# A change to a kernel

A Trainium2 kernel in raw Bass. Each change is traced through the code before it is run; then its result is given, and at the end why.

## The inputs

From the reference program:

~~~python
D_MODEL = 1024
BATCH = 1
SEQ = 1024
DEPTH = 1
GRID_W = 64
CTX_LEN = 256
D_SSD = D_MODEL
SSD_HEADDIM = 64
SSD_HEADS = D_SSD // SSD_HEADDIM
SSD_GROUPS = 4
SSD_HEADS_PER_GROUP = SSD_HEADS // SSD_GROUPS
SSD_STATE = 128
CONV_W = 5
CHUNK = 128
CONV_DIM = D_SSD + 2 * SSD_GROUPS * SSD_STATE
D_FOURIER = D_MODEL // 2
FOURIER_GROUPS = 4
FOURIER_CH = D_FOURIER // FOURIER_GROUPS
D_MIX = D_SSD + D_FOURIER
D_PROJ = D_SSD + CONV_DIM + 2 * SSD_HEADS + D_FOURIER
N_EXPERT_GROUPS = 4
EXPERTS_PER_GROUP = 8
N_EXPERTS = N_EXPERT_GROUPS * EXPERTS_PER_GROUP
TOP_K_INNER = 2
D_EXPERT = D_MODEL // 2
EXPERT_BLOCK = 128
EPS = 1e-6
SSM_WIDTH = D_MODEL // 2
SSM_GROUP_CH = 16
SSM_GROUPS = SSM_WIDTH // SSM_GROUP_CH
SSM_STATE = 64
SGU_WIDTH = D_MODEL // 2
SGU_HEADS = 8
SGU_HEAD_DIM = SGU_WIDTH // SGU_HEADS
SGU_CHUNK = 128
IN_WIDTH = SSM_WIDTH + 2 * SGU_WIDTH
N_GROUPS = 4
N_EXPERTS_2 = N_GROUPS * EXPERTS_PER_GROUP
TOP_K = 2
D_FF_EXPERT = D_MODEL // 2
def setup_inputs(seed=0):
    out = dict(first_inputs(seed))
    for name, value in second_inputs(seed + 1).items():
        if name != "x":
            out[name + "_2"] = value
    return out
def setup_inputs(seed=0):
    import zlib
    import numpy as np
    out = dict(_drawn_inputs(seed))
    spreads = {}
    factors = {}
    for name, (base, spread) in spreads.items():
        noise = np.random.default_rng([zlib.crc32(name.encode()), seed]).standard_normal(out[name].shape)
        drawn = base * np.exp(spread * noise) if base else spread * noise
        out[name] = jnp.asarray(drawn.astype(out[name].dtype))
    for name, factor in factors.items():
        out[name] = (out[name] * factor).astype(out[name].dtype)
    return out
~~~

## The kernel

This version passes the check below. Parts that the changes do not touch are left out, as marked.

~~~python
from contextlib import ExitStack
import concourse.bass as bass
from concourse import mybir
P = 128
D = 1024
SEQ = 1024
T = SEQ // P
J = D // P
N_EXPERTS = 32
SB = 64
PAIR = P + SB
NPAIR = 32
# ... lines 13 to 29 left out
def moe_phase(nc, tag, x_in, mod, norm_w, w_rg, b_rg, w_re, b_re, w_gate, w_up, w_down, final_w, x_out, yrows, pool_dma):
# ... lines 31 to 36 left out
    NE, NG = w_gate.shape[0], w_re.shape[0]
# ... lines 38 to 41 left out
    with ExitStack() as ctx:
# ... lines 43 to 55 left out
        with ExitStack() as c2:
# ... lines 57 to 89 left out
            sg = sb2("sg", [P, T])
# ... lines 91 to 142 left out
                def _(sp):
                    for t in range(T):
                        sp.dma_start(X[:, t, :], x_t[t]).then_inc(s_x[t], 16)
                    for t in range(T):
                        sp.wait_ge(s_xs, t + 1)
                        sp.dma_start(xr_t[t], xs[:, t, :]).then_inc(s_st, 16)
                    sp.wait_ge(s_blk, 1)
                    sp.dma_start(blk_dram.rearrange("o (i k) -> (o i) k", k=4), ids[0:NPAIR, :]).then_inc(s_st, 16)
                    sp.wait_ge(s_blk, 2)
                    sp.dma_start(slot_tok.rearrange("(a b) o -> a (b o)", b=SB), tab[:, :]).then_inc(s_st, 16)
                    sp.wait_ge(s_st, 16 * (T + 2))
# ... lines 154 to 229 left out
                    def link(ins):
                        n[0] += 1
                        ins.then_inc(s_d, 1)
                        v.wait_ge(s_d, n[0])
# ... lines 234 to 358 left out
        with ExitStack() as c2:
# ... lines 360 to 366 left out
            s_row = sem("row")
# ... lines 368 to 373 left out
            s_out = sem("out")
# ... lines 375 to 377 left out
                def _(pool):
                    for t in range(T):
                        if t >= GA:
                            pool.wait_ge(s_cm, t - GA + 1)
                        pool.indirect_dma_start(ya[:, t, :], None, yrows,
                                                bass.IndirectOffsetOnAxis(ap=pos1[:, t:t + 1], axis=0)).then_inc(s_ga[t % GA], 16)
                        pool.indirect_dma_start(yc[:, t, :], None, yrows,
                                                bass.IndirectOffsetOnAxis(ap=pos2[:, t:t + 1], axis=0)).then_inc(s_ga[t % GA], 16)
# ... lines 386 to 388 left out
                    def link(ins):
                        n[0] += 1
                        ins.then_inc(s_v, 1)
                        v.wait_ge(s_v, n[0])
# ... lines 393 to 411 left out
                def _(act):
                    for t in range(T + 1):
                        if t < T:
                            act.wait_ge(s_ga[t % GA], 32 * (t // GA + 1))
                            nc.scalar.activation(ya[:, t, :], ya[:, t, :], ACT.Copy, scale=gate1[:, t:t + 1]).then_inc(s_a, 1)
                        if t >= 1:
                            u = t - 1
                            act.wait_ge(s_cm, u + 1)
                            if u > 0:
                                act.wait_ge(s_q, u)
                            nc.scalar.activation(junk[:, :], X[:, u, :], ACT.Square, accum_out=ss[:, u:t]).then_inc(s_q, 1)
                            act.wait_ge(s_k, u + 1)
                            nc.scalar.activation(rstd[:, u:t], ss[:, u:t], ACT.Sqrt).then_inc(s_sd, 1)
                @block.sync
                def _(sp):
                    sp.dma_start(g2row[:, :], mod[5 * D:6 * D].partition_broadcast(P)).then_inc(s_row, 16)
                    sp.dma_start(frow[:, :], final_w.partition_broadcast(P)).then_inc(s_row, 16)
                    for t in range(T):
                        sp.wait_ge(s_f, t + 1)
                        sp.dma_start(out_t[t], X[:, t, :]).then_inc(s_out, 16)
                    sp.wait_ge(s_out, 16 * T)
def expert_pairs(nc, tag, weights, xr_dram, slot_tok, blk_dram, yrows, ident, s_idx, s_xb, sem):
    w_gate, w_up, w_down = weights
    NE, NF = w_gate.shape[0], w_gate.shape[2]
    JF = NF // P
    HF = NF // 2
    WF = J // 2 * NF
    assert WF == JF // 2 * D and D == 2 * NF
    with ExitStack() as ctx:
# ... lines 441 to 444 left out
        w_a = [sb(f"wa{p}", [P, WF]) for p in range(6)]
        w_b = [sb(f"wb{p}", [P, WF]) for p in range(6)]
# ... lines 447 to 473 left out
        with nc.Block() as block:
            @block.sync
            def _(sp):
                n = pairs(sp)
                sp.sem_inc(s_used, 12)
                with sp.Fori(0, n) as i:
# ... lines 480 to 487 left out
                    for p in (4, 5):
                        sp.wait_ge(s_used, 12 * i + p + 5)
                        sp.dma_start(w_a[p][:, :], piece(e_a, p)).then_inc(s_wa[p], 16)
                    for p in (4, 5):
                        sp.wait_ge(s_used, 12 * i + p + 7)
                        sp.dma_start(w_b[p][:, :], piece(e_b, p)).then_inc(s_wb[p], 16)
# ... lines 494 to 654 left out
class Chain:
    def __init__(self, engine, semaphore):
        self.engine, self.semaphore, self.n = engine, semaphore, 0
    def __call__(self, ins):
        self.n += 1
        ins.then_inc(self.semaphore, 1)
        self.engine.wait_ge(self.semaphore, self.n)
NQ4, CG = 4, 32
def mod_phase(nc, rows, w, b, out):
    G3 = out.shape[1] // 512 // NQ4
    n_r = len(rows)
    R = 6
    with ExitStack() as ctx:
        cs = ctx.enter_context(nc.sbuf_tensor("mod_c", [P, n_r, J], F32))
        sg = ctx.enter_context(nc.sbuf_tensor("mod_s", [P, n_r, J], F32))
        row = ctx.enter_context(nc.sbuf_tensor("mod_r", [P, G3, 512], F32))
        ring = ctx.enter_context(nc.sbuf_tensor("mod_ring", [P, R, NQ4, 512], F32))
        acc = ctx.enter_context(nc.psum_tensor("mod_acc", [P, G3, 512], F32))
        s_w = [ctx.enter_context(nc.semaphore(f"mod_w{r}")) for r in range(R)]
        s_c, s_b, s_silu, s_mm, s_row, s_out = (ctx.enter_context(nc.semaphore(f"mod_{k}"))
                                                for k in ("c", "b", "silu", "mm", "row", "out"))
        steps = [(g, j) for g in range(G3) for j in range(J)]
        w_v = w.rearrange("(p j) n -> p j n", j=J)
        with nc.Block() as block:
            @block.sync
            def _(sp):
                for i, (g, j) in enumerate(steps):
                    if i >= R:
                        sp.wait_ge(s_mm, i - R + 1)
                    sp.dma_start(ring[:, i % R, :, :].rearrange("p q n -> p (q n)"),
                                 w_v[:, j, g * NQ4 * 512:(g + 1) * NQ4 * 512]).then_inc(s_w[i % R], 16)
            @block.scalar
            def _(act):
                for r, src in enumerate(rows):
                    act.dma_start(cs[:, r, :], src.rearrange("(p j) -> p j", j=J)).then_inc(s_c, 16)
                b_v = b.rearrange("(g q n) -> q g n", q=NQ4, n=512)
                for q in range(NQ4):
                    act.dma_start(row[q * CG:q * CG + n_r, :, :], b_v[q].partition_broadcast(n_r)).then_inc(s_b, 16)
                act.wait_ge(s_c, 16 * n_r)
                nc.scalar.activation(sg[:, :, :], cs[:, :, :], ACT.Silu).then_inc(s_silu, 1)
                act.wait_ge(s_row, NQ4 * G3)
                o_v = out.rearrange("r (g q n) -> q r g n", q=NQ4, n=512)
                for q in range(NQ4):
                    act.dma_start(o_v[q], row[q * CG:q * CG + n_r, :, :]).then_inc(s_out, 16)
                act.wait_ge(s_out, 16 * NQ4)
            @block.tensor
            def _(pe):
                pe.wait_ge(s_silu, 1)
                for i, (g, j) in enumerate(steps):
                    pe.wait_ge(s_w[i % R], 16 * (i // R + 1))
                    for q in range(NQ4):
                        last = nc.tensor.matmul(acc[q * CG:q * CG + n_r, g, :], sg[:, :, j], ring[:, i % R, q, :],
                                                start=(j == 0), stop=(j == J - 1))
                    last.then_inc(s_mm, 1)
            @block.vector
            def _(v):
                v.wait_ge(s_b, 16 * NQ4)
                for g in range(G3):
                    v.wait_ge(s_mm, J * (g + 1))
# ... lines 714 to 739 stand in the diff
        for k, (_, w, _, out) in enumerate(parts):
            n = w.shape[1] // 512 // NQ4
            o_v = out.rearrange("r (g q n) -> q r g n", q=NQ4, n=512)
            for q in range(NQ4):
                sp.dma_start(o_v[q], row[q * CG:q * CG + 1, n0:n0 + n, :]).then_inc(s_out, 16)
            n0 += n
        sp.wait_ge(s_out, 16 * NQ4 * len(parts))
    def silu(act):
        for k, part in enumerate(parts):
            act.dma_start(cs[:, k, :], part[0].rearrange("(p j) -> p j", j=J)).then_inc(s_c, 16)
        act.wait_ge(s_z, 1)
        n0 = 0
        for k, (_, w, b, _) in enumerate(parts):
            n = w.shape[1] // 512 // NQ4
            b_v = b.rearrange("(g q n) -> q g n", q=NQ4, n=512)
            for q in range(NQ4):
                act.dma_start(row[q * CG:q * CG + 1, n0:n0 + n, :], b_v[q:q + 1]).then_inc(s_b, 16)
            n0 += n
        act.wait_ge(s_c, 16 * len(parts))
        nc.scalar.activation(sg[:, :, :], cs[:, :, :], ACT.Silu).then_inc(s_silu, 1)
    def products(pe, first, last_step):
        for i in range(first, last_step):
            n, k, g, j = steps[i]
            if i == 0:
                pe.wait_ge(s_silu, 1)
            pe.wait_ge(s_w[i % R], 16 * (i // R + 1))
            if j == 0 and n >= 2:
                pe.wait_ge(s_row, n - 1)
            for q in range(NQ4):
                last = nc.tensor.matmul(acc[q * CG:q * CG + 1, n % 2, :], sg[:, k, j:j + 1], ring[:, i % R, q, :],
                                        start=(j == 0), stop=(j == J - 1))
            last.then_inc(s_mm, 1)
    def finish(v, n):
        if n == 0:
# ... lines 774 to 780 stand in the diff
TT = T + NC
C0 = SEQ + 4
OUTW = C0 + NC * P
PADW = OUTW + CW - 1
def mixer1_in(nc, x_t, c_t, mod, norm1, w_v, conv_w, conv_b, ssd_norm, dt_bias, a_log, ident, masks, cwb, bT, cT,
# ... lines 786 to 804 left out
    with ExitStack() as ctx:
        def sb(name, shape, dt_=F32):
            return ctx.enter_context(nc.sbuf_tensor(f"xp_{name}", shape, dt_))
        def sem(name):
            return ctx.enter_context(nc.semaphore(f"xp_{name}"))
# ... lines 810 to 815 left out
        to = sb("to", [P, 4, 4, P])
# ... lines 817 to 822 left out
        steps = sb("steps", [P, 8, TT, 2 * H])
        draw, mag, u, w1, c1, lg, dt, da = (steps[:, n] for n in range(8))
        zrow = steps[:, :, :, :].rearrange("p n t h -> p (n t h)")[:, 8 * TT * 2 * H - D:]
        assert 4 * TT * 2 * H >= D
# ... lines 827 to 834 left out
        acc = ctx.enter_context(nc.psum_tensor("xp_acc", [P, 4, 512], F32))
# ... lines 836 to 844 left out
        s_hi, s_lo, s_mm, s_ev, s_pad, s_cv, s_ch, s_xc, s_tq, s_te, s_link = (
# ... lines 846 to 850 left out
        with nc.Block() as block:
            @block.gpsimd
            def _(pool):
                nc.gpsimd.memset(ONE[:, :], 1.0).then_inc(s_one, 1)
                nc.gpsimd.memset(zrow, 0.0).then_inc(s_zr, 1)
                pool.wait_ge(s_one, 1)
                for tile, op, sign in ((ident, ALU.is_equal, 1), (LE_, ALU.is_ge, 1), (GT, ALU.is_gt, -1),
                                       (GE, ALU.is_ge, -1), (LT, ALU.is_gt, 1)):
                    nc.gpsimd.affine_select(out=tile[:, :], in_=ONE[:, :], compare_op=op, fill=0.0, base=0,
                                            pattern=[[sign, P]], channel_multiplier=-sign).then_inc(s_mask, 1)
# ... lines 861 to 904 left out
            def _(pe):
# ... lines 906 to 914 left out
                def product(n, g):
# ... lines 916 to 927 left out
                    last.then_inc(s_mm, 1)
# ... lines 929 to 988 left out
            def _(act):
# ... lines 990 to 993 left out
                def drain(n, g):
                    i, (a, w) = at[n, g], PARTS[g]
                    act.wait_ge(s_mm, i + 1)
# ... lines 997 to 1191 left out
def ssd_scan(nc, masks, ident, xs_dram, b_dram, bT, cT, eend, etot, acs, lnd, a_dram, d_skip, z_dram, y_dram, ssq):
# ... lines 1193 to 1204 left out
    R = 3
    with ExitStack() as ctx:
# ... lines 1207 to 1232 left out
        s_z = [sem(f"z{r}") for r in range(2)]
        s_yd = [sem(f"yd{r}") for r in range(2)]
        s_in, s_b, s_r, s_e, s_ea, s_sq, s_xe, s_h, s_cbm, s_gm, s_yo, s_y, s_cb, s_o, s_st, s_dg, s_q, s_v, s_qe = (
# ... lines 1236 to 1239 left out
        with nc.Block() as block:
            @block.sync
            def _(sp):
# ... lines 1243 to 1267 left out
                for k in range(NK):
# ... lines 1269 to 1271 left out
                    for r in range(2):
                        sp.dma_start(ea[r * HD:(r + 1) * HD, :, :],
                                     a_dram[q, c].rearrange("(m r) l -> r m l", r=2)[r].partition_broadcast(HD)).then_inc(s_b, 16)
# ... lines 1275 to 1277 left out
                    if k in nth:
# ... lines 1279 to 1281 left out
                        sp.dma_start(zb[:, n % 2, :, :], z_dram[:, :, tok(k)]).then_inc(s_z[n % 2], 16)
# ... lines 1283 to 1288 left out
            def _(pe):
# ... lines 1290 to 1297 left out
                def products(k):
# ... lines 1299 to 1350 left out
            def _(act):
# ... lines 1352 to 1373 left out
                for k in range(NK):
                    act.wait_ge(s_b, 32 * (k + 1))
# ... lines 1376 to 1385 left out
            def _(v):
# ... lines 1387 to 1427 left out
                for k in range(NK):
# ... lines 1429 to 1441 left out
                    if k in nth:
                        v.wait_ge(s_dg, k + 1)
                        n = nth[k]
                        v.wait_ge(s_z[n % 2], 16 * (n // 2 + 1))
# ... lines 1446 to 1454 left out
def fourier(nc, f_dram, fh, fl, w_four, dft, rot, mod_parts):
    C = 512
    with ExitStack() as ctx:
        def sb(name, shape):
            return ctx.enter_context(nc.sbuf_tensor(f"fo_{name}", shape, F32))
        def ps(name, shape):
            return ctx.enter_context(nc.psum_tensor(f"fo_{name}", shape, F32))
        def sem(name):
            return ctx.enter_context(nc.semaphore(f"fo_{name}"))
# ... lines 1464 to 1469 left out
        bb = sb("bb", [P, 2, T, C])
        p_w = ps("w", [P, G, 2, P])
        p_u = ps("u", [P, 2, G, 2, P])
        p_f = ps("f", [P, 2, G, P])
# ... lines 1474 to 1480 stand in the diff
                mod_clear(pool)
            @block.sync
            def _(sp):
                sp.dma_start(tab[:, :, :], dft).then_inc(s_in, 16)
                sp.dma_start(wf[:, :, :], w_four.rearrange("g c d -> c g d")).then_inc(s_in, 16)
                sp.dma_start(rt[:, :, :, :], rot).then_inc(s_in, 16)
                sp.dma_start(fT[:, :, :], f_dram).then_inc(s_f, 16)
                mod_load(sp)
                mod_store(sp)
            @block.tensor
            def _(pe):
# ... lines 1492 to 1495 left out
                last.then_inc(s_w, 1)
                pe.wait_ge(s_cw, 1)
                pe.wait_ge(s_f, 16)
                for t in range(T):
# ... lines 1500 to 1505 left out
                    mod_products(pe, t, t + 1)
                mod_products(pe, T, 3 * T)
                pe.wait_ge(s_g, 1)
                for k2 in range(T):
                    if k2 >= 2:
                        pe.wait_ge(s_ol, k2 - 1)
                    for g in range(G):
                        for a in range(2):
# ... lines 1514 to 1520 stand in the diff
                for t in range(T):
                    act.wait_ge(s_u, t + 1)
                    nc.scalar.activation(ab[:, 0, t, :].rearrange("p (g c) -> p g c", g=G), p_u[:, t % 2, :, 0, :], ACT.Copy).then_inc(s_ev, 1)
                    nc.scalar.activation(ab[:, 1, t, :].rearrange("p (g c) -> p g c", g=G), p_u[:, t % 2, :, 1, :], ACT.Copy,
                                         scale=-1.0).then_inc(s_ev, 1)
                for k2 in range(T):
                    act.wait_ge(s_o, k2 + 1)
                    nc.scalar.activation(fh[:, :, k2::T], p_f[:, k2 % 2, :, :], ACT.Copy).then_inc(s_oe, 1)
            @block.vector
            def _(v):
                link = Chain(v, s_v)
                v.wait_ge(s_w, 1)
# ... lines 1533 to 1546 left out
                mod_finish(v, 0)
# ... lines 1548 to 1562 left out
                mod_finish(v, 1)
# ... lines 1564 to 1569 left out
                link(last)
                nc.vector.tensor_copy(ab[:, re, :, :], bb[:, re, :, :])
                nc.vector.tensor_scalar(ab[:, im, :, :], bb[:, im, :, :], -1.0, None, ALU.mult).then_inc(s_g, 1)
                mod_finish(v, 2)
                for k2 in range(T):
# ... lines 1575 to 1583 stand in the diff
    s_hi, s_lo = (ctx.enter_context(nc.semaphore(f"{tag}_{k}")) for k in ("hi", "lo"))
# ... lines 1585 to 1595 stand in the diff
            nc.scalar.activation(high, value(u), ACT.Copy).then_inc(s_hi, 1)
    def vector(v):
        for u, (_, high, low) in enumerate(units):
            v.wait_ge(s_hi, u + 1)
            nc.vector.tensor_tensor(low, value(u), high.bitcast(F32), ALU.subtract).then_inc(s_lo, 1)
    return sync, scalar, vector, s_lo, raw
def mix_out(nc, tag, ph, pl, part, w_parts, x_rows, gate, out_rows, R=2):
    K = ph.shape[1]
    with ExitStack() as ctx:
        wh = ctx.enter_context(nc.sbuf_tensor(f"{tag}_wh", [P, K, D], F32R))
        wl = ctx.enter_context(nc.sbuf_tensor(f"{tag}_wl", [P, K, D], F32R))
        grow = ctx.enter_context(nc.sbuf_tensor(f"{tag}_grow", [P, D], F32))
        acc = ctx.enter_context(nc.psum_tensor(f"{tag}_acc", [P, 4, D], F32))
        s_g = ctx.enter_context(nc.semaphore(f"{tag}_sg"))
        s_x = [ctx.enter_context(nc.semaphore(f"{tag}_sx{r}")) for r in range(2)]
        s_mm, s_t, s_y = (ctx.enter_context(nc.semaphore(f"{tag}_{k}")) for k in ("mm", "st", "sy"))
        s_o = [ctx.enter_context(nc.semaphore(f"{tag}_so{r}")) for r in range(2)]
# ... lines 1613 to 1617 left out
        split_sync, split_scalar, split_vector, s_lo, xb = split_stream(nc, ctx, f"{tag}s", units, D, R)
        with nc.Block() as block:
            @block.sync
            def _(sp):
                split_sync(sp)
                sp.dma_start(grow[:, :], gate.partition_broadcast(P)).then_inc(s_g, 16)
                sp.wait_ge(s_lo, len(units))
                for t in range(T):
                    if t >= 2:
                        sp.wait_ge(s_o[t % 2], 16 * (t // 2))
                    sp.dma_start(xb[t % 2][:, :], x_rows(t)).then_inc(s_x[t % 2], 16)
            @block.tensor
            def _(pe):
                for tp in range(T // 2):
                    if tp >= 2:
                        pe.wait_ge(s_y, 2 * (tp - 1))
                    for k in range(K):
                        if tp == 0:
                            pe.wait_ge(s_lo, len(units) // K * (k + 1))
                        for t in (2 * tp, 2 * tp + 1):
                            x_h, x_l = ph[:, k, t * P:(t + 1) * P], pl[:, k, t * P:(t + 1) * P]
                            for c in range(2):
                                o, cs = acc[:, t % 4, c * 512:(c + 1) * 512], slice(c * 512, (c + 1) * 512)
                                nc.tensor.matmul(o, x_h, wh[:, k, cs], start=(k == 0), stop=False)
                                nc.tensor.matmul(o, x_h, wl[:, k, cs], start=False, stop=False)
                                last = nc.tensor.matmul(o, x_l, wh[:, k, cs], start=False, stop=(k == K - 1))
                    last.then_inc(s_mm, 1)
            @block.vector
            def _(v):
                split_vector(v)
                v.wait_ge(s_g, 16)
                for t in range(T):
                    v.wait_ge(s_mm, t // 2 + 1)
                    nc.vector.tensor_tensor(acc[:, t % 4, :], acc[:, t % 4, :], grow[:, :], ALU.mult).then_inc(s_t, 1)
                    v.wait_ge(s_t, t + 1)
                    v.wait_ge(s_x[t % 2], 16 * (t // 2 + 1))
                    nc.vector.tensor_tensor(xb[t % 2][:, :], acc[:, t % 4, :], xb[t % 2][:, :], ALU.add).then_inc(s_y, 1)
            @block.scalar
            def _(act):
                split_scalar(act)
                for t in range(T):
                    act.wait_ge(s_y, t + 1)
                    act.dma_start(out_rows(t), xb[t % 2][:, :]).then_inc(s_o[t % 2], 16)
                for r in range(2):
                    act.wait_ge(s_o[r], 16 * len(range(r, T, 2)))
def mixer1_out(nc, tag, fh, fl, y_dram, ssq, ncol, w_y, w_f, x_rows, gate, out_rows):
    KY, KF, R, TH, RX = J, G, 4, T // 2, 3
    K = KY + KF
    korder = list(range(KY, K)) + list(range(KY))
    with ExitStack() as ctx:
        def sb(name, shape, dt_=F32):
            return ctx.enter_context(nc.sbuf_tensor(f"{tag}_{name}", shape, dt_))
        def sem(name):
            return ctx.enter_context(nc.semaphore(f"{tag}_{name}"))
# ... lines 1672 to 1676 left out
        acc = ctx.enter_context(nc.psum_tensor(f"{tag}_acc", [P, TH, D], F32))
        s_raw = [sem(f"raw{r}") for r in range(R)]
        s_x, s_o = [sem(f"sx{r}") for r in range(RX)], [sem(f"so{r}") for r in range(RX)]
        s_g, s_sd, s_rs, s_sc, s_hi, s_lo, s_k, s_mm, s_t, s_y = (
            sem(k) for k in ("sg", "sd", "rs", "sc", "hi", "lo", "k", "mm", "st", "sy"))
# ... lines 1682 to 1698 left out
        with nc.Block() as block:
            @block.sync
            def _(sp):
                for u in range(len(units)):
                    if u >= R:
                        sp.wait_ge(s_lo, u - R + 1)
                    sp.dma_start(source(u)[1], source(u)[0]).then_inc(s_raw[u % R], 16)
                    if u == R:
                        sp.dma_start(grow[:, :], gate.partition_broadcast(P)).then_inc(s_g, 16)
                for t in range(T):
                    if t >= RX:
                        sp.wait_ge(s_o[t % RX], 16 * (t // RX))
                    sp.dma_start(xb[t % RX][:, :], x_rows(t)).then_inc(s_x[t % RX], 16)
            @block.tensor
            def _(pe):
                def step(t, k):
                    if k < KY:
                        tok = slice(t % TH * P, (t % TH + 1) * P)
                        x_h, x_l = yh[:, k, tok], yl[:, k, tok]
                    else:
                        x_h, x_l = fh[:, k - KY, t * P:(t + 1) * P], fl[:, k - KY, t * P:(t + 1) * P]
                    for c in range(2):
                        cs = slice(c * 512, (c + 1) * 512)
                        o = acc[:, t % TH, cs]
                        nc.tensor.matmul(o, x_h, wh[:, k, cs], start=(k == korder[0]), stop=False)
                        nc.tensor.matmul(o, x_h, wl[:, k, cs], start=False, stop=False)
                        last = nc.tensor.matmul(o, x_l, wh[:, k, cs], start=False, stop=(k == korder[-1]))
                    return last
# ... lines 1727 to 1731 left out
                for t in range(TH, T):
# ... lines 1733 to 1737 left out
                    last.then_inc(s_mm, 1)
# ... lines 1739 to 1760 left out
            def _(v):
# ... lines 1762 to 1789 left out
                for t in range(T):
                    if t < TH:
                        v.wait_ge(s_k, K)
                    else:
                        v.wait_ge(s_mm, t - TH + 1)
# ... lines 1795 to 1798 left out
def mixer1_phase(nc, x, ctx_in, mod, norm1, w_in, conv_w, conv_b, dt_bias, a_log, d_skip, ssd_norm, w_four, w_out,
# ... lines 1800 to 1808 left out
    with ExitStack() as top:
        ident = top.enter_context(nc.sbuf_tensor("x1_ident", [P, P], F32))
        ssq = top.enter_context(nc.sbuf_tensor("x1_ssq", [P, SEQ], F32))
        cwb = top.enter_context(nc.sbuf_tensor("x1_cwb", [P, (CW + 1) * 16 + J], F32))
        with ExitStack() as mid:
            def sb(name, shape):
                return mid.enter_context(nc.sbuf_tensor(f"x1_{name}", shape, F32))
# ... lines 1816 to 1821 left out
        fh, fl = (top.enter_context(nc.sbuf_tensor(f"x1_{n}", [P, G, SEQ], F32R)) for n in ("fh", "fl"))
        fourier(nc, f_dram, fh, fl, w_four, dft, rot, mod_parts)
        mixer1_out(nc, "x1o", fh, fl, y_dram, ssq, cwb[:, (CW + 1) * 16:], w_out[0:D, :].rearrange("(m p) n -> p m n", p=P),
                   w_out[D:D + G * P, :].rearrange("(g p) n -> p g n", p=P), lambda t: x_t[t], mod[0, 2 * D:3 * D], lambda t: out_t[t])
def store(nc, tag, src, dst):
    with nc.semaphore(f"{tag}_s") as s_st:
        with nc.Block() as block:
            @block.sync
            def _(sp):
                sp.dma_start(dst, src).then_inc(s_st, 16)
                sp.wait_ge(s_st, 16)
# ... lines 1833 to 1846 left out
M2 = W2 // P
SH, SHD = 8, 64
LN_EPS = 1e-5
TWO_PI = 6.283185307179586
CW1 = 6.28125
# ... lines 1852 to 1863 stand in the diff
        steps = [(m, h) for m in range(D // P) for h in range(2)]
        w_v = [w.rearrange("(m p) n -> p m n", p=P) for w in (w_a, w_b)]
        y_v = (ya_dram, yb_dram)
        def w_unit(n, k):
            return w_v[k][:, :, n * 512:(n + 1) * 512], wh[:, n, k, :, :], wl[:, n, k, :, :]
        def y_unit(k, h):
            tok = slice(h * 512, (h + 1) * 512)
            return y_v[k][:, :, tok], yh[:, k, :, tok], yl[:, k, :, tok]
# ... lines 1872 to 1912 stand in the diff
                    act.dma_start(m_dram[:, m, h * 512:(h + 1) * 512], gs[:, i % 4, 0, :]).then_inc(s_o[i % 4], 16)
                for r in range(4):
                    act.wait_ge(s_o[r], 16 * len(range(r, len(steps), 4)))
def load(nc, tag, dst, src):
    with nc.semaphore(f"{tag}_s") as s_ld:
        with nc.Block() as block:
            @block.sync
            def _(sp):
                sp.dma_start(dst, src).then_inc(s_ld, 16)
                sp.wait_ge(s_ld, 16)
def mixer2_front(nc, h_t, mod, norm1, w_in, w_gate, b_gate, a_re, a_im, b_re, b_im, c_re, c_im, d_skip, log_step,
                 w_glu, b_glu, ln_g, ln_b, sgu_w, sgu_b, ident, ya_dram, yb_dram, gates):
# ... lines 1925 to 1929 left out
    wl_v = w_glu.rearrange("(k p) n -> p k n", p=P)
# ... lines 1931 to 1946 left out
    with ExitStack() as ctx:
        def sb(name, shape, dt_=F32, to=ctx):
            return to.enter_context(nc.sbuf_tensor(f"xq_{name}", shape, dt_))
        def sem(name):
            return ctx.enter_context(nc.semaphore(f"xq_{name}"))
# ... lines 1952 to 1963 left out
        acc = ctx.enter_context(nc.psum_tensor("xq_acc", [P, 4, 512], F32))
# ... lines 1965 to 1967 left out
        s_hi, s_lo, s_mm, s_ev, s_ya = (sem(k) for k in ("hi", "lo", "mm", "ev", "ya"))
# ... lines 1969 to 1985 left out
        def product(pe, n, g, x_h, x_l):
# ... lines 1987 to 1995 left out
            last.then_inc(s_mm, 1)
        def gate(act, n, g):
            i, o, m = at[n, g], 2 * (n - G0) + g, n - G0
            act.wait_ge(s_mm, i + 1)
            if o >= RO:
                act.wait_ge(s_o[o % RO], 16 * (o // RO))
            nc.scalar.activation(ob[:, o % RO, :], acc[:, i % 4, :], ACT.Sigmoid, bias=bcol[:, m:m + 1]).then_inc(s_ev, 1)
            act.wait_ge(s_ev, i + 1)
            act.dma_start(gates[m // 8][m % 8][:, g * 512:(g + 1) * 512], ob[:, o % RO, :]).then_inc(s_o[o % RO], 16)
        with ExitStack() as st:
# ... lines 2006 to 2031 left out
            s_z = [sem(f"z{r}") for r in range(2)]
# ... lines 2033 to 2036 left out
            s_w, s_l, s_bs, s_b, s_c, s_wm, s_cv, s_ca, s_cx, s_cd = (
# ... lines 2038 to 2051 left out
            with nc.Block() as block:
                @block.gpsimd
                def _(pool):
                    nc.gpsimd.memset(ones[:, :], 1.0).then_inc(s_one, 1)
                    nc.gpsimd.memset(zero, 0.0).then_inc(s_one, 1)
                    pool.wait_ge(s_one, 2)
                    for tile, op, sign in ((ident, ALU.is_equal, 1), (tril, ALU.is_ge, -1)):
                        nc.gpsimd.affine_select(out=tile[:, :], in_=ones[:, :], compare_op=op, fill=0.0, base=0,
                                                pattern=[[sign, P]], channel_multiplier=-sign).then_inc(s_mask, 1)
                    for n in range(NB + 2):
                        low(pool, n)
                @block.sync
                def _(sp):
# ... lines 2065 to 2069 left out
                    sp.dma_start(brow[2 * D // P:NR, :], b_glu.rearrange("(m p) -> m p", p=P)).then_inc(s_cin, 16)
# ... lines 2071 to 2079 left out
                    sp.dma_start(ws[:, :, :], sgu_w.rearrange("h t s -> t h s")).then_inc(s_w, 16)
                    sp.dma_start(lg[:, :], ln_g.partition_broadcast(P)).then_inc(s_l, 16)
                    sp.dma_start(lb[:, :], ln_b.partition_broadcast(P)).then_inc(s_l, 16)
# ... lines 2083 to 2085 left out
                    for r in range(2):
                        sp.dma_start(bsb[r * SHD:(r + 1) * SHD, :, :],
                                     sgu_b.rearrange("(m r) t -> r m t", r=2)[r].partition_broadcast(SHD)).then_inc(s_bs, 16)
                    for k, b in enumerate((b_re, b_im)):
                        for r in range(2):
                            sp.dma_start(bb[r * SN:(r + 1) * SN, k, :, :], b.rearrange("(q r) n h -> r n q h", r=2)[r]).then_inc(s_b, 16)
                    sp.wait_ge(s_tl, T)
                    for k, c in enumerate((c_re, c_im)):
                        for r in range(2):
                            sp.dma_start(crow[:, k, :, r * SN:(r + 1) * SN], c.rearrange("(q r) h n -> r h q n", r=2)[r]).then_inc(s_c, 16)
                    for n in range(3, NB + 2):
                        weights(sp, n)
                    for h in range(2):
                        sp.wait_ge(s_yb, T // 2 * (h + 1))
                        sp.dma_start(yb_dram[:, :, h * 512:(h + 1) * 512], uch[:, :, h * 512:(h + 1) * 512]).then_inc(s_zf, 16)
                    sp.wait_ge(s_zf, 48)
                @block.tensor
                def _(pe):
# ... lines 2104 to 2123 left out
                    def c_turned():
                        pe.wait_ge(s_c, 64)
# ... lines 2126 to 2284 left out
                        link(nc.vector.tensor_copy(phase8[0], g("cs")))
# ... lines 2286 to 2391 left out
        with ExitStack() as st:
# ... lines 2393 to 2408 left out
            gs = sa("gs", [P, W2])
# ... lines 2410 to 2431 left out
            with nc.Block() as block:
                @block.gpsimd
                def _(pool):
                    for n in range(NB + 2, NCH):
                        low(pool, n)
                @block.sync
                def _(sp):
# ... lines 2439 to 2452 left out
                    for m in range(M2):
                        sp.wait_ge(s_ya, 2 * (m + 1))
                        sp.dma_start(ya_dram[:, m, :], yo[:, m % 2, :]).then_inc(s_yo[m % 2], 16)
# ... lines 2456 to 2517 left out
                def _(act):
# ... lines 2519 to 2547 left out
                    for i, (n, g) in enumerate(order[done[NB - 1]:]):
                        if n < L0:
                            gate(act, n, g)
                        else:
                            j, k = at[n, g], 2 * (n - L0) + g
                            o = 2 * (L0 - G0) + k
                            act.wait_ge(s_mm, j + 1)
# ... lines 2555 to 2559 left out
                            nc.scalar.activation(ob[:, o % RO, :], acc[:, j % 4, :], ACT.Sigmoid, bias=bcol[:, b:b + 1]).then_inc(s_ev, 1)
# ... lines 2561 to 2568 left out
                        if i == NS2 // 2 + 1:
                            act.wait_ge(s_pb, qof["G", 0] + 1)
                            nc.scalar.activation(gs[:, :], slot(qof["G", 0]), ACT.Copy).then_inc(s_ba, 1)
# ... lines 2572 to 2578 left out
                def _(v):
# ... lines 2580 to 2586 left out
                    cs, sn = hre, him
# ... lines 2588 to 2625 left out
                    tt(z_im, z_im, cs, ALU.mult)
# ... lines 2627 to 2663 left out
                    for k in range(2 * M2):
                        m, g = k // 2, k % 2
                        n = L0 + m
                        o = 2 * (L0 - G0) + k
                        v.wait_ge(s_ev, at[n, g] + 1)
                        if m >= 2:
                            v.wait_ge(s_yo[m % 2], 16)
                        nc.vector.tensor_tensor(yo[:, m % 2, :].rearrange("p (c t) -> p t c", t=TC)[:, 4 * g:4 * g + 4, :],
# ... lines 2672 to 2678 stand in the diff
    m_dram = nc.dram_tensor("x2_m", (P, D // P, SEQ), F32, kind="Internal").ap()
    gates = nc.dram_tensor("x2_gates", (2, D // P, P, SEQ), F32, kind="Internal").ap()
    with ExitStack() as top:
# ... lines 2682 to 2688 stand in the diff
def free_semaphores(nc):
    used = list(nc.released_uncleared_semaphores)
    with nc.Block() as block:
        @block.gpsimd
        def _(pool):
            pool.sem_clear(range(min(used), max(used) + 1))
def two_blocks(nc, i, out):
    with ExitStack() as ctx:
        pool_dma = [ctx.enter_context(nc.semaphore(f"pool_dma{k}")) for k in range(2 * POOL_DMA_SEMAPHORES)]
        run_blocks(nc, i, out, pool_dma)
def run_blocks(nc, i, out, pool_dma):
    mod1 = nc.dram_tensor("mod1", (2, 6 * D), F32, kind="Internal").ap()
    yrows = nc.dram_tensor("yrows", (NPAIR * PAIR, D), F32, kind="Internal").ap()
    mod2 = nc.dram_tensor("mod2", (1, 6 * D), F32, kind="Internal").ap()
    stage = [nc.dram_tensor(f"stage{k}", (SEQ, D), F32, kind="Internal").ap() for k in range(3)]
    mod_phase(nc, [i["c"][0], i["c_ctx"]], i["w_mod"][0][:, 0:2 * D], i["b_mod"][0][0:2 * D], mod1[:, 0:2 * D])
    mixer1_phase(nc, i["x"][0], i["ctx"][0], mod1, *(i[n][0] for n in (
# ... lines 2706 to 2712 stand in the diff
    free_semaphores(nc)
# ... lines 2714 to 2720 stand in the diff
        i["norm_f_g_2"], out[0], yrows, pool_dma[POOL_DMA_SEMAPHORES:])
def kernel(**inputs):
    import numpy as _np
    import concourse.bacc as _bacc
    from concourse import mybir as _mybir
# ... lines 2726 to 2737 left out
~~~

## The check

Each version is built for the chip and then run in the instruction-level simulator with its race detector on. The run must end, and the outputs must be finite and agree with the reference within bounds. A version can fail by a data race, a semaphore race, a deadlock, NaN or inf, wrong values, a read of memory that it has not written, or a refusal by the build. The simulator fills memory that was never written with NaN and refuses most reads of bytes that still belong to an earlier tile.

## Change 1, to the kernel above

~~~diff
--- before.py
+++ after.py
@@ -714,26 +714,28 @@
                     for q in range(NQ4):
                         r = slice(q * CG, q * CG + n_r)
                         nc.vector.tensor_tensor(row[r, g, :], acc[r, g, :], row[r, g, :], ALU.add).then_inc(s_row, 1)
-def mod_tiles(nc, ctx, parts, acc):
-    R = 5
+def mod_tiles(nc, ctx, parts, acc, tag, R=5):
     groups = [(k, g) for k, part in enumerate(parts) for g in range(part[1].shape[1] // 512 // NQ4)]
     steps = [(n, k, g, j) for n, (k, g) in enumerate(groups) for j in range(J)]
     NG, ready = len(groups), J
-    cs = ctx.enter_context(nc.sbuf_tensor("mt_c", [P, len(parts), J], F32))
-    sg = ctx.enter_context(nc.sbuf_tensor("mt_s", [P, len(parts), J], F32))
-    row = ctx.enter_context(nc.sbuf_tensor("mt_row", [P, NG, 512], F32))
-    ring = ctx.enter_context(nc.sbuf_tensor("mt_ring", [P, R, NQ4, 512], F32))
-    s_w = [ctx.enter_context(nc.semaphore(f"mt_w{r}")) for r in range(R)]
-    s_z, s_c, s_b, s_silu, s_mm, s_row, s_out = (ctx.enter_context(nc.semaphore(f"mt_{k}"))
+    cs = ctx.enter_context(nc.sbuf_tensor(f"{tag}_c", [P, len(parts), J], F32))
+    sg = ctx.enter_context(nc.sbuf_tensor(f"{tag}_s", [P, len(parts), J], F32))
+    row = ctx.enter_context(nc.sbuf_tensor(f"{tag}_row", [P, NG, 512], F32))
+    ring = ctx.enter_context(nc.sbuf_tensor(f"{tag}_ring", [P, R, NQ4, 512], F32))
+    s_w = [ctx.enter_context(nc.semaphore(f"{tag}_w{r}")) for r in range(R)]
+    s_z, s_c, s_b, s_silu, s_mm, s_row, s_out = (ctx.enter_context(nc.semaphore(f"{tag}_{k}"))
                                                  for k in ("z", "c", "b", "silu", "mm", "row", "out"))
     def clear(pool):
         nc.gpsimd.memset(row[:, :, :], 0.0).then_inc(s_z, 1)
     def load(sp):
-        for i, (n, k, g, j) in enumerate(steps):
-            if i >= R:
-                sp.wait_ge(s_mm, i - R + 1)
-            sp.dma_start(ring[:, i % R, :, :].rearrange("p q n -> p (q n)"),
-                         parts[k][1].rearrange("(p j) n -> p j n", j=J)[:, j, g * NQ4 * 512:(g + 1) * NQ4 * 512]).then_inc(s_w[i % R], 16)
+        for i in range(len(steps)):
+            step(sp, i)
+    def step(sp, i):
+        n, k, g, j = steps[i]
+        if i >= R:
+            sp.wait_ge(s_mm, i - R + 1)
+        sp.dma_start(ring[:, i % R, :, :].rearrange("p q n -> p (q n)"),
+                     parts[k][1].rearrange("(p j) n -> p j n", j=J)[:, j, g * NQ4 * 512:(g + 1) * NQ4 * 512]).then_inc(s_w[i % R], 16)
     def store(sp):
         sp.wait_ge(s_row, NG)
         n0 = 0
@@ -774,7 +776,7 @@
             v.wait_ge(s_b, 16 * NQ4 * len(parts))
         v.wait_ge(s_mm, J * (n + 1))
         nc.vector.tensor_tensor(row[:, n, :], acc[:, n % 2, :], row[:, n, :], ALU.add).then_inc(s_row, 1)
-    return clear, load, store, silu, products, finish, len(steps)
+    return clear, load, step, store, silu, products, finish, len(steps)
 H, G, HD, NS, CW = 16, 4, 64, 128, 5
 HG = H // G
 NC = 256 // P
@@ -1474,7 +1476,8 @@
         s_in, s_f, s_w, s_cw, s_u, s_ev, s_v, s_g, s_o, s_oe = (sem(k) for k in ("in", "f", "w", "cw", "u", "ev", "v", "g", "o", "oe"))
         s_ol = sem("ol")
         p_m = p_w[:, :, :, :].rearrange("p (b g) a c -> p b (g a c)", b=2)
-        mod_clear, mod_load, mod_store, mod_silu, mod_products, mod_finish, n_mod = mod_tiles(nc, ctx, mod_parts, p_m)
+        mod_clear, mod_load, mod_step, mod_store, mod_silu, mod_products, mod_finish, n_mod = mod_tiles(nc, ctx, mod_parts, p_m, "mt")
+        assert n_mod == 3 * T
         with nc.Block() as block:
             @block.gpsimd
             def _(pool):
@@ -1514,7 +1517,6 @@
                             last = nc.tensor.matmul(p_f[:, k2 % 2, g, :], ab[:, a, k2, g * P:(g + 1) * P], rt[:, a, k2, :],
                                                     start=(a == 0), stop=(a == 1))
                     last.then_inc(s_o, 1)
-                    mod_products(pe, 3 * T + 2 * k2, min(n_mod, 3 * T + 2 * k2 + 2))
             @block.scalar
             def _(act):
                 mod_silu(act)
@@ -1575,9 +1577,6 @@
                     v.wait_ge(s_oe, k2 + 1)
                     nc.vector.tensor_tensor(fl[:, :, k2::T], p_f[:, k2 % 2, :, :], fh[:, :, k2::T].bitcast(F32),
                                             ALU.subtract).then_inc(s_ol, 1)
-                    if k2 == T // 2:
-                        mod_finish(v, 3)
-                mod_finish(v, 4)
 def split_stream(nc, ctx, tag, units, width, R):
     raw = [ctx.enter_context(nc.sbuf_tensor(f"{tag}_raw{r}", [P, width], F32)) for r in range(R)]
     s_raw = [ctx.enter_context(nc.semaphore(f"{tag}_raw{r}")) for r in range(R)]
@@ -1585,11 +1584,13 @@
     def value(u):
         v, shape = raw[u % R][:, :], units[u][1].shape
         return v if len(shape) == 2 else v.rearrange("p (a b) -> p a b", b=shape[2])
-    def sync(sp):
+    def sync(sp, then={}):
         for u, (src, _, _) in enumerate(units):
             if u >= R:
                 sp.wait_ge(s_lo, u - R + 1)
             sp.dma_start(value(u), src).then_inc(s_raw[u % R], 16)
+            if u in then:
+                then[u]()
     def scalar(act):
         for u, (_, high, _) in enumerate(units):
             act.wait_ge(s_raw[u % R], 16 * (u // R + 1))
@@ -1852,12 +1853,13 @@
 CW2 = 0.0019350051879882812
 CW3 = TWO_PI - CW1 - CW2
 PI_IN = 3.1415925
-def merge(nc, ya_dram, yb_dram, gates, w_a, w_b, m_dram):
+def merge(nc, ya_dram, yb_dram, gates, w_a, w_b, m_dram, mod_part):
     with ExitStack() as ctx:
         wh, wl = (ctx.enter_context(nc.sbuf_tensor(f"mg_w{n}", [P, 2, 2, M2, 512], F32R)) for n in "hl")
         yh, yl = (ctx.enter_context(nc.sbuf_tensor(f"mg_y{n}", [P, 2, M2, SEQ], F32R)) for n in "hl")
         gs = ctx.enter_context(nc.sbuf_tensor("mg_gs", [P, 4, 2, 512], F32))
-        acc = ctx.enter_context(nc.psum_tensor("mg_acc", [P, 4, 2, 512], F32))
+        acc = ctx.enter_context(nc.psum_tensor("mg_acc", [P, 3, 2, 512], F32))
+        p_m = ctx.enter_context(nc.psum_tensor("mg_mod", [P, 2, 512], F32))
         s_g = [ctx.enter_context(nc.semaphore(f"mg_g{r}")) for r in range(4)]
         s_o = [ctx.enter_context(nc.semaphore(f"mg_o{r}")) for r in range(4)]
         s_mm, s_v, s_m = (ctx.enter_context(nc.semaphore(f"mg_{k}")) for k in ("mm", "v", "m"))
@@ -1872,41 +1874,56 @@
         units = [w_unit(0, 0), y_unit(0, 0), w_unit(0, 1), y_unit(1, 0), y_unit(0, 1), y_unit(1, 1), w_unit(1, 0), w_unit(1, 1)]
         needed = {(0, 0): 2, (0, 1): 4, (1, 0): 5, (1, 1): 6, (8, 0): 7, (8, 1): 8}
         split_sync, split_scalar, split_vector, s_lo, _ = split_stream(nc, ctx, "mgs", units, M2 * 512, 3)
+        s_pz = ctx.enter_context(nc.semaphore("mg_pz"))
+        mod_clear, _, mod_step, mod_store, mod_silu, mod_products, mod_finish, n_mod = mod_tiles(nc, ctx, [mod_part], p_m, "ma", 3)
         with nc.Block() as block:
             @block.sync
             def _(sp):
-                split_sync(sp)
+                split_sync(sp, {2: lambda: mod_step(sp, 0), 3: lambda: mod_step(sp, 1), 4: lambda: mod_step(sp, 2)})
                 for i, (m, h) in enumerate(steps):
+                    if 3 + i < n_mod:
+                        mod_step(sp, 3 + i)
                     if i >= 4:
                         sp.wait_ge(s_o[i % 4], 16 * (i // 4))
                     for k in range(2):
                         sp.dma_start(gs[:, i % 4, k, :], gates[k][m][:, h * 512:(h + 1) * 512]).then_inc(s_g[i % 4], 16)
+                mod_store(sp)
+            @block.gpsimd
+            def _(pool):
+                mod_clear(pool)
             @block.tensor
             def _(pe):
                 for i, (m, h) in enumerate(steps):
                     n, c, tok = m // 4, slice((m % 4) * P, (m % 4 + 1) * P), slice(h * 512, (h + 1) * 512)
-                    if i >= 4:
-                        pe.wait_ge(s_m, i - 3)
+                    if i >= 3:
+                        pe.wait_ge(s_m, i - 2)
                     for k in range(2):
                         if (i, k) in needed:
                             pe.wait_ge(s_lo, needed[i, k])
-                        o = acc[:, i % 4, k, :]
+                        o = acc[:, i % 3, k, :]
                         for j in range(M2):
                             nc.tensor.matmul(o, wh[:, n, k, j, c], yh[:, k, j, tok], start=(j == 0), stop=False)
                             nc.tensor.matmul(o, wh[:, n, k, j, c], yl[:, k, j, tok], start=False, stop=False)
                             last = nc.tensor.matmul(o, wl[:, n, k, j, c], yh[:, k, j, tok], start=False, stop=(j == M2 - 1))
                     last.then_inc(s_mm, 1)
+                    if i == 0:
+                        pe.wait_ge(s_pz, 1)
+                    mod_products(pe, i, i + 1)
             @block.vector
             def _(v):
+                nc.vector.memset(p_m[:, :, :], 0.0).then_inc(s_pz, 1)
                 split_vector(v)
                 link = Chain(v, s_v)
                 for i, (m, h) in enumerate(steps):
                     v.wait_ge(s_mm, i + 1)
                     v.wait_ge(s_g[i % 4], 32 * (i // 4 + 1))
-                    link(nc.vector.tensor_tensor(gs[:, i % 4, :, :], acc[:, i % 4, :, :], gs[:, i % 4, :, :], ALU.mult))
+                    link(nc.vector.tensor_tensor(gs[:, i % 4, :, :], acc[:, i % 3, :, :], gs[:, i % 4, :, :], ALU.mult))
                     nc.vector.tensor_tensor(gs[:, i % 4, 0, :], gs[:, i % 4, 0, :], gs[:, i % 4, 1, :], ALU.add).then_inc(s_m, 1)
+                    if i % J == J - 1:
+                        mod_finish(v, i // J)
             @block.scalar
             def _(act):
+                mod_silu(act)
                 split_scalar(act)
                 for i, (m, h) in enumerate(steps):
                     act.wait_ge(s_m, i + 1)
@@ -2672,7 +2689,7 @@
                                                 yT[:, m, g * 512:(g + 1) * 512].rearrange("p (t c) -> p t c", c=P),
                                                 ob[:, o % RO, :].rearrange("p (t c) -> p t c", c=P), ALU.mult).then_inc(s_ya, 1)
 def mixer2_phase(nc, h_in, mod, norm1, w_in, w_gate, b_gate, a_re, a_im, b_re, b_im, c_re, c_im, d_skip, log_step,
-                 w_glu, b_glu, ln_g, ln_b, sgu_w, sgu_b, w_a, w_b, w_out, h_out):
+                 w_glu, b_glu, ln_g, ln_b, sgu_w, sgu_b, w_a, w_b, w_out, h_out, mod_part):
     h_t, out_t = (a.rearrange("(t p) d -> t p d", p=P) for a in (h_in, h_out))
     yb_dram = nc.dram_tensor("x2_yb", (P, M2, SEQ), F32, kind="Internal").ap()
     ya_dram = nc.dram_tensor("x2_ya", (P, M2, SEQ), F32, kind="Internal").ap()
@@ -2682,7 +2699,7 @@
         with nc.sbuf_tensor("x2_ident", [P, P], F32) as ident:
             mixer2_front(nc, h_t, mod, norm1, w_in, w_gate, b_gate, a_re, a_im, b_re, b_im, c_re, c_im, d_skip, log_step,
                          w_glu, b_glu, ln_g, ln_b, sgu_w, sgu_b, ident, ya_dram, yb_dram, gates)
-        merge(nc, ya_dram, yb_dram, gates, w_a, w_b, m_dram)
+        merge(nc, ya_dram, yb_dram, gates, w_a, w_b, m_dram, mod_part)
         ph, pl = (top.enter_context(nc.sbuf_tensor(f"x2_m{n}", [P, D // P, SEQ], F32R)) for n in ("h", "l"))
         mix_out(nc, "x2o", ph, pl, m_dram, [w_out.rearrange("(m p) n -> p m n", p=P)], lambda t: h_t[t], mod[2 * D:3 * D],
                 lambda t: out_t[t], R=4)
@@ -2706,7 +2723,7 @@
         "norm1", "w_in", "conv_w", "conv_b", "dt_bias", "a_log", "d_skip", "ssd_norm", "w_four", "w_out")),
         i["dft"], i["rot"], yrows, stage[0],
         [(i["c"][0], i["w_mod"][0][:, 2 * D:], i["b_mod"][0][2 * D:], mod1[0:1, 2 * D:]),
-         (i["c_2"][0], i["w_ada_2"][0], i["b_ada_2"][0], mod2)])
+         (i["c_2"][0], i["w_ada_2"][0][:, 0:2 * D], i["b_ada_2"][0][0:2 * D], mod2[:, 0:2 * D])])
     free_semaphores(nc)
     moe_phase(nc, "m1", stage[0], mod1[0], *(i[n][0] for n in (
         "norm2", "w_rg", "b_rg", "w_re", "b_re", "w_eg", "w_eu", "w_ed")), i["final_norm"], stage[1], yrows, pool_dma[:POOL_DMA_SEMAPHORES])
@@ -2714,7 +2731,7 @@
     mixer2_phase(nc, stage[1], mod2[0], *(i[n + "_2"][0] for n in (
         "norm1_g", "w_in", "w_gate", "b_gate", "ssm_a_re", "ssm_a_im", "ssm_b_re", "ssm_b_im", "ssm_c_re", "ssm_c_im",
         "ssm_d", "ssm_log_step", "w_glu", "b_glu", "sgu_ln_g", "sgu_ln_b", "sgu_w", "sgu_b", "w_branch_a", "w_branch_b",
-        "w_out")), stage[2])
+        "w_out")), stage[2], (i["c_2"][0], i["w_ada_2"][0][:, 2 * D:], i["b_ada_2"][0][2 * D:], mod2[:, 2 * D:]))
     free_semaphores(nc)
     moe_phase(nc, "m2", stage[2], mod2[0], *(i[n + "_2"][0] for n in (
         "norm2_g", "w_router_group", "b_router_group", "w_router_expert", "b_router_expert", "w1", "w3", "w2")),
~~~

### Trace

1. Hunks in order.
- `mod_tiles` gains `tag`, `R`; `load` is split into `step(sp, i)`, which is returned.
- `fourier`: unpacks eight values, asserts `n_mod == 3 * T`; drops `mod_products` in the `k2` loop and `mod_finish` 3 and 4.
- `split_stream.sync` gains `then`.
- `merge`: `acc` goes to `[P, 3, 2, 512]`; new PSUM `p_m` `[P, 2, 512]`; new `s_pz`; a second `mod_tiles` ("ma", R=3) runs on sync, gpsimd, tensor, vector, scalar.
- `mixer2_phase` passes `mod_part`.
- `run_blocks`: `mod2[:, 0:2D]` is made in `fourier`, `mod2[:, 2D:]` in `merge`.

2. Counts in `fourier`. Part 0 has 4D = 4096 columns, 4096 // 512 // 4 = 2 groups. Part 1 now has 2048 columns, 1 group. NG = 3, steps = 24 = 3T, so the assert holds. Before, part 1 had 6144 columns, 3 groups, NG = 5, 40 steps, which matches the removed `3T + 2*k2` calls and finishes 3 and 4. Remaining products cover steps 0..23, remaining finishes 0, 1, 2; `store` waits `s_row >= 3`, reached by `mod_finish(v, 2)`.

3. Waits that leave with the removed calls: `s_w`, `s_row` on PE and `s_mm` on vector, all private to `mod_tiles`. `p_f` stays guarded by `s_ol`, `s_o`, `s_oe`, which are unchanged. Nothing in the `k2` loop touches `p_m` any more.

4. Who writes `mod2` before each read? `mixer2_front` receives `mod`; its reads lie in lines left out. `mix_out` reads `mod[2D:3D]` into `grow`, after `merge`. In `merge`, `mod_store` ends with `sp.wait_ge(s_out, 16 * NQ4 * len(parts))` = 64, so all four stores have landed before the sync stream of that block ends. `o_v[q]` covers both groups, columns 2D..6D of `mod2`. The second `moe_phase` reads later still.

5. Space in `merge`. PSUM: `acc` 6 banks plus `p_m` 2 banks = 8, as before. SBUF per partition: `wh`, `wl` 32 KiB each, `yh`, `yl` 32 KiB each, `gs` 16, three `raw` of 8 = 24: 168 KiB. New: `ring` 3×4×512×4 = 24 KiB, `row` 2×512×4 = 4 KiB, `cs` and `sg` 32 bytes each: 196 KiB and 64 bytes. The Trainium skill, "SBUF — State Buffer", gives about 208 KiB usable, leaving 12 KiB. `x2_ident` is closed before `merge`, and `ph`, `pl` open after it. New semaphores: 3 + 7 + 1 = 11; the phase total cannot be formed from the printed lines.

6. Mod counts in `merge`: 4096 columns, NG = 2, n_mod = 16, and `merge` has 16 steps, so `mod_products(pe, i, i + 1)` indexes 0..15. Loads: steps 0, 1, 2 after units 2, 3, 4; then `3 + i` for i = 0..12 gives 3..15. Each is issued once. Finishes at i = 7 (n=0) and i = 15 (n=1).

7. Ring reuse. Step 3 uses slot 0 and waits mod `s_mm >= 1`; step 9, slot 0, waits `>= 7`; step 15, slot 0, waits `>= 13`. The increment sits on the last of the four matmuls of the step; the Trainium skill, "TensorE: Matmul & The Clock Gate", states that matmuls complete in program order, so it covers all four. PE waits `s_w[i % 3] >= 16 * (i // 3 + 1)`: 16 at i=0, 64 at i=9, 96 at i=15. One DMA per slot is in flight, since the next waits for the consumer.

8. Does the mod wait on the sync queue close a cycle? Sync trip i waits mod `s_mm >= i + 1` before issuing `gs` for trip i. PE mod step i needs main step i, which needs `s_m >= i - 2`, vector trip i−3, which needs `gs` of sync trip i−3, already issued. Mod step i needs ring load i, issued at sync trip i−3 or inside the split. Trip 0: PE needs `s_lo >= 4`, `s_pz`, `s_silu`, `s_w[0]`. The split loads wait only on `s_lo`; mod steps 0..2 have no wait as i < R. Vector finishes the eight split units without PE. At i=7, `mod_finish(v, 0)` waits mod `s_mm >= 8`, needing PE trip 7 and thus `s_m >= 5`, given earlier. At i=15 it waits 16, needing `s_m >= 13`. No dependency points to a later trip; within a trip, sync waits on PE, and vector on both.

9. Scalar start. `mod_silu` issues the `cs` load, waits `s_z` (gpsimd memset of `row`, no wait before it), issues four bias loads, waits `s_c >= 16`, runs Silu. Only then `split_scalar` starts; none of these depend on the split. `finish` waits `s_b >= 64`, the full count of the four loads, and the bias loads follow the memset through `s_z`.

10. `acc` with three slots. PE trip 3 writes slot 0 after `s_m >= 1`; trip 15 writes slot 0 after `s_m >= 13`, vector trip 12, slot 0. `s_m` comes from the add, which follows the `link` wait on the multiply that read `acc`, so the read is complete. Vector reads slot `i % 3` after `s_mm >= i + 1`. Each slot is two whole banks. `s_g` waits are on the full 32, and the next pair on that slot waits `s_o`.

11. Is `p_m` read where nothing wrote? `finish` reads `acc[:, n % 2, :]` over 128 partitions, while the matmuls write only partitions 0, 32, 64, 96. `nc.vector.memset(p_m...)` writes both banks in fp32 first, legal for VectorE. PE waits `s_pz >= 1` before its first mod matmul; vector reads after mod `s_mm >= 8`, which descends from `s_pz`. By the Trainium skill, "PSUM — Partial Sum Buffer", a starting matmul clears bits over bank × written quadrant and leaves data, so the unwritten partitions keep zero. The four groups per bank sit in four different quadrants and do not clear each other.

12. Bank conflicts. The memset touches only the `p_m` banks while PE trip 0 writes `acc`. `mod_finish(v, 0)` reads bank n=0 while PE writes bank n=1 in steps 8..15; bank 0 is never rewritten, and the `n >= 2` wait never arises. `mod_finish(v, 1)` runs after all matmuls. Vector neighbours: the memset precedes the split subtract, the finishes follow the `gs` add; no shared bytes. `row[:, 0]` and `row[:, 1]` are disjoint, and `store` waits `s_row >= 2`.

13. Names and default. Tags "mt" and "ma" differ; `then={}` is never mutated, so `mix_out` behaves as before.

14. Weighing. No fault was followed to a failure. The riskiest new access is the full-partition read of `p_m` in `mod_finish`, closed by the memset with `pe.wait_ge(s_pz, 1)` and `v.wait_ge(s_mm, J * (n + 1))`. The remaining doubt rests on unprinted lines: reads of `mod` in `mixer2_front` and the semaphore total. The forecast is a pass.

Verdict before the run: it passes the check (chance of passing: 82 in 100).

### Result

The version passed the check. It also gave the right result on a Trainium2 chip.

## Why change 1 passed

A near version read memory that it had not written, or went out of bounds:

~~~text
RuntimeError: Attempt to read data for psum tensor mg_mod (id: 26) accessed memory that's potentially conflicting with
  - xq_pt (line 1978, 
~~~

From that version to this one:

~~~diff
--- before.py
+++ after.py
@@ -1875,4 +1875,5 @@
         needed = {(0, 0): 2, (0, 1): 4, (1, 0): 5, (1, 1): 6, (8, 0): 7, (8, 1): 8}
         split_sync, split_scalar, split_vector, s_lo, _ = split_stream(nc, ctx, "mgs", units, M2 * 512, 3)
+        s_pz = ctx.enter_context(nc.semaphore("mg_pz"))
         mod_clear, _, mod_step, mod_store, mod_silu, mod_products, mod_finish, n_mod = mod_tiles(nc, ctx, [mod_part], p_m, "ma", 3)
         with nc.Block() as block:
@@ -1906,7 +1907,10 @@
                             last = nc.tensor.matmul(o, wl[:, n, k, j, c], yh[:, k, j, tok], start=False, stop=(j == M2 - 1))
                     last.then_inc(s_mm, 1)
+                    if i == 0:
+                        pe.wait_ge(s_pz, 1)
                     mod_products(pe, i, i + 1)
             @block.vector
             def _(v):
+                nc.vector.memset(p_m[:, :, :], 0.0).then_inc(s_pz, 1)
                 split_vector(v)
                 link = Chain(v, s_v)
~~~

The exposed place is the read in `finish`: `nc.vector.tensor_tensor(row[:, n, :], acc[:, n % 2, :], row[:, n, :], ALU.add)`, where `acc` is the new `p_m` ("mg_mod"). It reads all 128 partitions, while the matmuls write `acc[q * CG:q * CG + 1, n % 2, :]`, only partitions 0, 32, 64, 96. The rule comes from the check and the message: for most reads, this one included, bytes must be written under the tensor's own name before they are read. Without the memset, 124 of the partitions read are never written under `mg_mod`, and the message reports that the read meets bytes of the earlier tensor `xq_pt`, whose shape is not printed. It names no instruction, but `finish` is the only printed reader of `p_m`.

`nc.vector.memset(p_m[:, :, :], 0.0).then_inc(s_pz, 1)` writes both banks. `pe.wait_ge(s_pz, 1)` holds the first mod matmul behind it, so the zeros cannot land on a partial sum, and `v.wait_ge(s_mm, J * (n + 1))` puts the read after both. The Trainium skill, "PSUM — Partial Sum Buffer", states that a starting matmul clears bits, not data, so the zeros stay.

In `fourier` the same read is likely covered because `p_m` there is a view of `p_w`, written earlier in lines left out.

`store` sends only `row[q * CG:q * CG + 1, ...]`, so the stale partitions would likely not reach `mod2` on a chip; not run.

The trace in hindsight. Step 11 decided it: it set the 128-partition read of `p_m` against the four written partitions and closed it with the memset and `s_pz`. Step 4 rested on left-out lines for the reads of `mod` in `mixer2_front`, and took for granted that `mix_out` starts only after the block of `merge` ends. Step 5 could not form the semaphore total, and its SBUF sum assumed M2 = 4 and 4 bytes for `F32R`, neither printed. The result settles these doubts: the build found space and semaphores, and no read of `mod2` came before its store.

To carry over. When a helper is reused with a freshly allocated PSUM tensor in place of a view of one already written, compare the partitions its matmuls write with the partitions its evacuation reads. Any gap can be closed either by a read narrowed to the written partitions, as in `mod_phase`, or by a write under the new name, ordered before the first matmul into those banks, here with a semaphore.
